# A change to a kernel

A Trainium2 kernel in raw Bass. Each change is traced through the code before it is run; then its result is given, and at the end why.

## The inputs

From the reference program:

~~~python
D_MODEL = 2048
BATCH = 1
SEQ = 512
DEPTH = 1
DEC_BATCH = 8
DEC_SEQ = 16
PAST_LEN = 128
CHUNK = 64
N_PREV_CHUNKS = 8
BAND_PAST = N_PREV_CHUNKS * CHUNK
BAND = BAND_PAST + CHUNK
C_CONV = D_MODEL // 2
C_ATTN = D_MODEL - C_CONV
HEAD_DIM = 64
N_HEADS = C_ATTN // HEAD_DIM
CONV_WIDTH = 31
REL_CLIP = 256
N_KEYS = 128
N_EXPERTS = N_KEYS * N_KEYS
PEER_HEADS = 8
PEER_TOPK = 16
D_KEY = 256
D_HALF = D_KEY // 2
PEER_BLOCK = 128
N_IN = 2 * C_CONV + 3 * C_ATTN
EPS = 1e-6
kernel_name = 'hybrid_conv_bandattn_peer_stream_step'
_drawn_inputs = setup_inputs
def setup_inputs(seed: int = 0) -> dict:
    key = jax.random.key(seed)
    ks = jax.random.split(key, 24)
    f32 = jnp.float32
    def nrm(k, shape, s):
        return s * jax.random.normal(k, shape, f32)
    cache_len = min(BAND_PAST, PAST_LEN)
    return {
        'x_prompt': nrm(ks[0], (BATCH, SEQ, D_MODEL), 1.0),
        'x_sample': nrm(ks[1], (DEC_BATCH, DEC_SEQ, D_MODEL), 1.0),
        'c_prompt': nrm(ks[2], (BATCH, D_MODEL), 1.0),
        'c_sample': nrm(ks[3], (DEC_BATCH, D_MODEL), 1.0),
        'cache_conv': nrm(ks[4], (DEPTH, DEC_BATCH, CONV_WIDTH - 1, C_CONV), 0.5),
        'cache_attn_k': nrm(ks[5], (DEPTH, DEC_BATCH, cache_len, N_HEADS, HEAD_DIM), 1.0),
        'cache_attn_v': nrm(ks[6], (DEPTH, DEC_BATCH, cache_len, N_HEADS, HEAD_DIM), 1.0),
        'norm1_g': 1.0 + nrm(ks[7], (DEPTH, D_MODEL), 0.05),
        'norm2_g': 1.0 + nrm(ks[8], (DEPTH, D_MODEL), 0.05),
        'w_ada': nrm(ks[9], (DEPTH, D_MODEL, 6 * D_MODEL), 0.5 * D_MODEL ** -0.5),
        'b_ada': nrm(ks[10], (DEPTH, 6 * D_MODEL), 0.02),
        'w_in': nrm(ks[11], (DEPTH, D_MODEL, N_IN), D_MODEL ** -0.5),
        'w_dw': nrm(ks[12], (DEPTH, CONV_WIDTH, C_CONV), CONV_WIDTH ** -0.5),
        'b_dw': nrm(ks[13], (DEPTH, C_CONV), 0.02),
        'conv_ln_g': 1.0 + nrm(ks[14], (DEPTH, C_CONV), 0.05),
        'conv_ln_b': nrm(ks[15], (DEPTH, C_CONV), 0.02),
        'rel_bias_table': nrm(ks[16], (DEPTH, N_HEADS, 2 * REL_CLIP + 1), 0.3),
        'w_out': nrm(ks[17], (DEPTH, D_MODEL, D_MODEL), D_MODEL ** -0.5),
        'w_pq': nrm(ks[18], (DEPTH, D_MODEL, PEER_HEADS * D_KEY), D_MODEL ** -0.5),
        'sub_keys': nrm(ks[19], (DEPTH, 2, N_KEYS, D_HALF), D_HALF ** -0.5),
        'u_experts': nrm(ks[20], (DEPTH, N_EXPERTS, D_MODEL), D_MODEL ** -0.5),
        'v_experts': nrm(ks[21], (DEPTH, N_EXPERTS, D_MODEL), 0.5),
        'final_g': 1.0 + nrm(ks[22], (D_MODEL,), 0.05),
    }
def setup_inputs(seed=0):
    import zlib
    import numpy as np
    out = dict(_drawn_inputs(seed))
    spreads = {}
    factors = {'norm2_g': 2.868,
     'b_dw': 6.945,
     'conv_ln_g': 5.151,
     'conv_ln_b': 8.0,
     'rel_bias_table': 4.572}
    for name, (base, spread) in spreads.items():
        noise = np.random.default_rng([zlib.crc32(name.encode()), seed]).standard_normal(out[name].shape)
        drawn = base * np.exp(spread * noise) if base else spread * noise
        out[name] = __import__('jax').numpy.asarray(drawn.astype(out[name].dtype))
    for name, factor in factors.items():
        out[name] = (out[name] * factor).astype(out[name].dtype)
    return out
~~~

## The kernel

This version passes the check below. Parts that the changes do not touch are left out, as marked.

~~~python
import concourse.bass as bass
from concourse import mybir
from contextlib import ExitStack
def hybrid_encoder_step(nc, ins, outs):
    F32 = mybir.dt.float32
    U32 = mybir.dt.uint32
    ALU = mybir.AluOpType
    ACT = mybir.ActivationFunctionType
    AX = mybir.AxisListType
    P = 128
    D = 2048
    KT = D // P
    CC = 1024
    CT = CC // P
    NB, NS = 8, 16
    TP = 4
    T = TP + 1
    NP = TP * P
    NT = T * P
    NCND = 1 + NB
    WID = 31
    CTX = WID - 1
    NH, DH = 16, 64
    EXT = 640
    XLEN = NP + P - 1
    NPH, TOPK, NKEY = 8, 16, 128
    NG = T * NPH
    EPS = 1e-6
    NEG = -1e30
    BW = 256
    NEXP = NKEY * NKEY
    NRING = 4
    NU = 4
    NV = 2
    PW = 512
    PAIR = 2 * P
    NDENSE = 4
    ctx = ExitStack()
    with ctx:
        def sem(name):
            return ctx.enter_context(nc.semaphore(name))
        R0 = ctx.enter_context(nc.sbuf_tensor("R0", [P, NRING * KT * BW], F32))
        RB = ctx.enter_context(nc.sbuf_tensor("RB", [P, 2 * T * D + 12400], F32))
        MS = ctx.enter_context(nc.sbuf_tensor("MS", [P, 3776], F32))
        PB = [ctx.enter_context(nc.psum_tensor(f"bank{i}", [P, 512], F32)) for i in range(8)]
        R2 = T * D
        R3 = RB[:, 2 * T * D:]
        def r12(a, n, p=P):
            return RB[0:p, a:a + n]
        ms_at = [0]
        def misc(n):
            ms_at[0] += n
            return MS[:, ms_at[0] - n:ms_at[0]]
        ring = R0[:, :].rearrange("p (s k n) -> p s k n", s=NRING, k=KT)
        ident = misc(P)
        mean_w = misc(P)
# ... lines 57 to 64 left out
        sm = misc(64)
        skT = misc(2 * NKEY).rearrange("p (h n) -> p h n", h=2)
        VS = misc(1280)
        part = sm[:, 24:44].rearrange("p (t c) -> p t c", c=4)
# ... lines 69 to 79 left out
        junk1 = R3[:, T * D:T * D + D]
        ccx = RB[0:120, 2 * T * D + T * D:2 * T * D + T * D + 2 * CC].rearrange("p (h n) -> p h n", h=2)
        hT = r12(0, KT * NT).rearrange("p (k n) -> p k n", k=KT)
        cat = r12(R2, KT * NT).rearrange("p (k n) -> p k n", k=KT)
        UPW, USW = CTX + NP, CTX + NS
        uP = R3[:, 0:CT * UPW].rearrange("p (c n) -> p c n", c=CT)
        uS = R3[:, CT * UPW:CT * (UPW + NB * USW)].rearrange("p (c b n) -> p c b n", c=CT, b=NB)
        UEND = CT * (UPW + NB * USW)
# ... lines 88 to 90 left out
        ost = r12(0, 4096).rearrange("p (b n) -> p b n", b=4)
        sP = r12(0, 4096).rearrange("p (b i n) -> p b i n", b=2, i=TP)
        uC = r12(4096, CC).rearrange("p (c n) -> p c n", c=CT)
        pT = r12(4096, 1536)
# ... lines 95 to 103 left out
        g1b = R3[:, 8192:12288].rearrange("p (b n) -> p b n", b=2)
        otmp = VS[:, 0:512].rearrange("p (b n) -> p b n", b=2)
        A2 = R3[:, 0:2 * D].rearrange("p (b n) -> p b n", b=2)
        B2 = R3[:, 2 * D:4 * D].rearrange("p (b n) -> p b n", b=2)
        n2g = B2[:, 0]
        h2T = r12(R2, KT * NT).rearrange("p (k n) -> p k n", k=KT)
        q2s = VS.rearrange("p (b n) -> p b n", b=2)
        S = R3[:, 0:T * D].rearrange("p (t r n) -> p t r n", t=T, r=16)
        wq = [R0[:, 8192 + i * D:8192 + (i + 1) * D].rearrange("p (k n) -> p k n", k=KT) for i in range(4)]
        ux = [R0[:, i * D:(i + 1) * D] for i in range(NU)]
        Sc = R0[:, 4 * D:5 * D]
        h2c = R0[:, 5 * D:6 * D]
        vring = [R0[:, 6 * D + i * D:6 * D + (i + 1) * D] for i in range(NV)]
        oneh = [R0[:, 6 * D + i * 1024:6 * D + (i + 1) * 1024].rearrange("p (o k n) -> p o k n", o=2, k=4) for i in range(4)]
        acc = Sc
        W = RB[:, 0:NKEY * PAIR].rearrange("p (i t) -> p i t", i=NKEY)
        x1r = [RB[:, 0:D], RB[:, D:2 * D], RB[:, 6 * D:7 * D]]
        g2b, fgb, g2s = RB[:, 2 * D:3 * D], RB[:, 3 * D:4 * D], RB[:, 7 * D:8 * D]
        accd = [RB[:, 4 * D:5 * D], RB[:, 5 * D:6 * D]]
        tk_at = [P]
        def tk(n):
            tk_at[0] += n
            return MS[:, tk_at[0] - n:tk_at[0]]
        ms_top = ms_at[0] - 1280
        MT = MS[:, ms_top:]
        expert = [tk(P).bitcast(U32) for _ in range(2)]
        dots = [tk(P) for _ in range(2)]
        first, second, weight = ([tk(P), tk(P), MT[:, i * P:(i + 1) * P]] for i in range(3))
        turned = [MT[:, (3 + 3 * i) * P:(6 + 3 * i) * P].rearrange("p (o t) -> p o t", o=3) for i in range(2)]
        iota_row = MT[:, 9 * P:10 * P]
        tv2, ti2, tf2 = tk(32), tk(32).bitcast(U32), tk(32)
# ... lines 135 to 137 left out
        taf, tbf, tef = (tk(16) for _ in range(3))
        tsum, trc = tk(8), tk(8)
        iota_u, iota_f = tk(16).bitcast(U32), tk(16)
        fin = tk(16)
        assert ms_at[0] <= 3776 and tk_at[0] <= P * 3 + 256 + 512 + 256 + 64 + 256 + 256 + 144 + 64
        assert ms_top + 10 * P <= 3776
        mod_d = nc.dram_tensor("mod_scratch", (NCND, 6 * D), F32)
        ext_d = nc.dram_tensor("ext_scratch", (NH, P, EXT), F32)
        biasC_d = nc.dram_tensor("biasC_scratch", (NH, P, P), F32)
        x1_d = nc.dram_tensor("x1_scratch", (T, P, D), F32)
        h2_d = nc.dram_tensor("h2_scratch", (T, P, D), F32)
        S_d = nc.dram_tensor("keyscore_scratch", (T, P, D), F32)
        def rows(t, p, n, off=0):
            return bass.AP(tensor=t, offset=off, ap=[*p, [1, n]])
        xp = ins["x_prompt"].rearrange("o (t p) n -> (o t) p n", p=P)
        xs = ins["x_sample"].rearrange("b s n -> (b s) n")
        kvo = {}
        for kind in "kv":
            kvo[kind, 0] = outs[f"new_{kind}_prompt"].rearrange("l o (t p) h d -> (l o t) p (h d)", p=P)
            kvo[kind, 1] = outs[f"new_{kind}_sample"].rearrange("l b s h d -> (l b s) (h d)")
        kcache = ins["cache_attn_k"].rearrange("l b k h d -> k (l b) (h d)")
        vcache = ins["cache_attn_v"].rearrange("l b k h d -> k (l b) (h d)")
        yp = outs["y_prompt"].rearrange("o (t p) n -> (o t) p n", p=P)
        ys = outs["y_sample"].rearrange("b s n -> (b s) n")
        u_tab = ins["u_experts"].rearrange("l e n -> (l e) n")
        v_tab = ins["v_experts"].rearrange("l e n -> (l e) n")
        wv = {n: ins[n].rearrange("l (k p) n -> p (l k) n", p=P) for n in ("w_ada", "w_in", "w_out", "w_pq")}
        w_in_s = [sem(f"weights_{j}") for j in range(NRING)]
# ... lines 166 to 195 left out
        v_in = [sem(f"v_rows_{i}") for i in range(NU)]
        v_piece = [sem(f"v_rows_dense_{i}") for i in range(NV)]
        s_iota, s_row = sem("iota"), sem("iota_row_u")
        idx_rdy, dots_done, v_used = sem("idx_ready"), sem("dots"), sem("v_used")
        sub_rdy, exp_rdy, gel_rdy, w_rdy = sem("gate_logits"), sem("gate_exp"), sem("gelu"), sem("weights_ready")
        S_free = sem("keyscores_free")
        tr_done, tr_read = sem("picks_turned"), sem("turned_copied")
        oh_rdy, oh_used, w_read = sem("onehots"), sem("onehots_used"), sem("W_copied")
        vp_used, acc_read = sem("v_piece_used"), sem("dense_read")
        s_x1t = [sem(f"x1_saved_{t}") for t in range(T)]
        s_n2, s_A2 = sem("n2g_in"), sem("A2_ready")
        s_h2s, s_Ss = sem("h2_saved"), sem("keyscores_saved")
        s_h2in, s_Sin = sem("h2_in"), sem("keyscores_in")
        s_fin, s_fin2, s_y, s_yst = sem("final_in"), sem("final_in_last"), sem("y_ready"), sem("y_stored")
        f_v, f_r = sem("f_var"), sem("f_sqrt")
        s_dve = sem("dve_chain")
        dve_passed, pool_passed = sem("dve_passed"), sem("pool_passed")
        class Chain:
            def __init__(self, eng, s):
                self.eng, self.s, self.n, self.base = eng, s, 0, 0
            def mark(self, ins):
                ins.then_inc(self.s, 1)
                self.n += 1
            def sync(self):
                self.eng.wait_ge(self.s, self.base + self.n)
            def link(self, ins):
                self.mark(ins)
                self.sync()
        def loop(eng, ch, n0, n1, per, body):
            at = ch.n
            with eng.Fori(n0, n1) as i:
                ch.base = (i - n0) * per if n0 else i * per
                body(i)
                assert ch.n - at == per, (ch.n - at, per)
            ch.base, ch.n = 0, at + per * (n1 - n0)
        NM1, NM = 2 * D // BW, 6 * D // BW
        ring_adj = [16 * (n - 14) for n in (8, 8, 20, 20)]
        block = ctx.enter_context(nc.Block())
        @block.sync
        def _(sp):
            def load(name, j, col):
                sp.dma_start(ring[:, j], wv[name][:, :, bass.ds(col, BW)]).then_inc(w_in_s[j], 16)
            for j in range(NRING):
                load("w_ada", j, j * BW)
            with sp.Fori(1, NM1 // 4) as it:
                for j in range(NRING):
                    sp.wait_ge(mod_done, it * 4 + (j - 3))
                    load("w_ada", j, it * (4 * BW) + j * BW)
            for j in range(2):
# ... lines 245 to 249 left out
            def beside(w, b, more):
                for a in range(2, 6 if more else 4):
                    sp.wait_ge(mod_done, w * 4 + (NM1 + a - 1))
                    load("w_ada", 2 + a % 2, w * (4 * BW) + (NM1 + a) * BW)
                if more:
                    sp.wait_ge(z_done, w * 2 + 2)
                    load("w_in", b, w * BW + 2 * BW)
# ... lines 257 to 278 left out
            def load_pq(n):
                sp.dma_start(wq[n % 4], wv["w_pq"][:, :, n * P:(n + 1) * P]).then_inc(w_q[n % 4], 16)
# ... lines 281 to 288 left out
                sp.dma_start(h2_d[t], x1[:, t]).then_inc(s_h2s, 16)
            for n in range(4, 2 * NPH):
                sp.wait_ge(q_done, n - 3)
                load_pq(n)
            sp.wait_ge(s_se, 2 * NPH)
            for t in range(2, T):
                sp.dma_start(S_d[t], S[:, t]).then_inc(s_Ss, 16)
            sp.wait_ge(q_done, 2 * NPH)
            sp.wait_ge(s_h2s, 16 * 3)
            sp.dma_start(h2c, h2_d[2]).then_inc(s_h2in, 16)
            sp.wait_ge(s_Ss, 16 * 3)
            sp.dma_start(Sc, S_d[2]).then_inc(s_Sin, 16)
            def finals(pair):
                for i in range(2):
                    sp.dma_start(x1r[i], x1_d[2 * pair + i]).then_inc(s_fin, 16)
                sp.dma_start(g2b, rows(mod_d, [[0, P]], D, 5 * D)).then_inc(s_fin, 16)
                sp.dma_start(fgb, rows(ins["final_g"].tensor, [[0, P]], D)).then_inc(s_fin, 16)
            for pair in range(2):
                sp.wait_ge(oh_used, 64 * (pair + 1))
                for i in range(NKEY):
                    if i >= NV:
                        sp.wait_ge(vp_used, NKEY * pair + i - NV + 1)
                    if i == 68:
                        finals(pair)
                        if pair == 1:
                            sp.dma_start(x1r[2], x1_d[TP]).then_inc(s_fin2, 16)
                            for b in range(NB):
                                sp.dma_start(g2s[NS * b:NS * b + NS],
                                             rows(mod_d, [[0, NS]], D, (1 + b) * 6 * D + 5 * D)).then_inc(s_fin2, 16)
                    sp.dma_start(vring[i % NV], v_tab[i * P:(i + 1) * P, :]).then_inc(v_piece[i % NV], 16)
                if pair == 0:
                    for i in range(2):
                        sp.wait_ge(s_y, i + 1)
                        sp.dma_start(yp[i], x1r[i]).then_inc(s_yst, 16)
            sp.wait_ge(s_y, 3)
            sp.dma_start(ys, x1r[2]).then_inc(s_yst, 16)
            for i in range(2):
                sp.wait_ge(s_y, 4 + i)
                sp.dma_start(yp[2 + i], x1r[i]).then_inc(s_yst, 16)
            sp.wait_ge(s_yst, 16 * T)
        @block.gpsimd
        def _(pool):
            ch = Chain(pool, s_pool)
            dma = pool.dma_start
            dma(cnd[0:1, :], ins["c_prompt"]).then_inc(s_small, 16)
            dma(cnd[1:NCND, :], ins["c_sample"]).then_inc(s_small, 16)
# ... lines 335 to 339 left out
            dma(ext[:, 255:EXT - 1], ins["rel_bias_table"].rearrange("l h n -> (l h) n")[:, 0:384]).then_inc(s_small, 16)
            dma(mrow, rows(ins["b_ada"].tensor, [[0, NCND]], 2 * D)).then_inc(s_bada, 16)
            dma(mrow2, rows(ins["b_ada"].tensor, [[0, NCND]], 4 * D, 2 * D)).then_inc(s_bada, 16)
            ch.link(pool.memset(ident, 0.0))
            pool.affine_select(out=ident, in_=ident, compare_op=ALU.not_equal, fill=1.0, base=0,
# ... lines 345 to 350 left out
            pool.affine_select(out=bm, in_=bm, compare_op=ALU.is_ge, fill=NEG, base=NS - 1,
                               pattern=[[NS, NB], [0, NS]], channel_multiplier=-1).then_inc(s_const, 1)
            for t in range(TP):
                dma(xt[:, t], xp[t]).then_inc(s_x, 16)
            dma(xt[:, TP], xs).then_inc(s_x, 16)
            dma(outs["new_conv_sample"].rearrange("l b k c -> (l b) k c")[:, 0:CTX - NS, :],
                ins["cache_conv"].rearrange("l b k c -> (l b) k c")[:, NS:CTX, :]).then_inc(s_cso, 16)
# ... lines 358 to 368 left out
            for h in range(NH):
                dma(biasC_d[h].rearrange("(b s) n -> b s n", s=NS),
                    rows(ext_d, [[0, NB], [EXT - 1, NS]], P, h * P * EXT + 383)).then_inc(s_bc, 16)
            pool.wait_ge(mod_free, 4 + NM)
            dma(mod_d[:, 2 * D:], mrow2).then_inc(mod_saved, 16)
            for v in range(4 * T):
                j, t = divmod(v, T)
# ... lines 376 to 378 left out
            for i in range(7):
# ... lines 380 to 386 left out
                else:
                    dma(kvo["k", 0][i - 2] if i < 6 else kvo["k", 1], ost[:, i % 4]).then_inc(s_ost[i % 4], 16)
            for i in range(4):
                pool.wait_ge(s_vst[i], 16 * T)
# ... lines 391 to 394 left out
            def k_cache(hp):
                if hp >= 2:
                    pool.wait_ge(kct_T, hp - 1)
                dma(kC[:, hp % 2], kcache[:, :, hp * P:(hp + 1) * P]).then_inc(s_kc[hp % 2], 16)
            def values(hp):
                pb, cs = hp % 2, slice(hp * P, (hp + 1) * P)
                if hp >= 2:
                    pool.wait_ge(pv_done, 2 * (hp - 1))
                dma(vP[:, pb, 0:TP], kvo["v", 0].rearrange("t p n -> p t n")[:, :, cs]).then_inc(s_hp[pb], 16)
                dma(vP[:, pb, TP], kvo["v", 1][:, cs]).then_inc(s_hp[pb], 16)
                dma(vC[:, pb], vcache[:, :, cs]).then_inc(s_hp[pb], 16)
            k_cache(0)
            for h in range(NH):
                hp, b = divmod(h, 2)
                if h >= 2:
                    pool.wait_ge(sc_read, h - 1)
                dma(biasP[:, b], rows(ext_d, [[EXT - 1, P]], 512, h * P * EXT + 127)).then_inc(s_b[b], 16)
                dma(biasC[:, b], biasC_d[h]).then_inc(s_b[b], 16)
                if b == 0 and h + 2 < NH:
# ... lines 414 to 418 left out
            for t in range(TP):
                dma(x1[:, t], xp[t]).then_inc(s_x5, 16)
            dma(x1[:, TP], xs).then_inc(s_x5, 16)
            def spread(dst, chunk, s):
                dma(dst(0), rows(mod_d, [[0, P]], D, chunk * D)).then_inc(s, 16)
                for b in range(NB):
                    dma(dst(1)[NS * b:NS * b + NS], rows(mod_d, [[0, NS]], D, (1 + b) * 6 * D + chunk * D)).then_inc(s, 16)
            pool.wait_ge(mod_saved, 16)
            spread(lambda b: g1b[:, b], 2, s_g1)
            pool.wait_ge(s_lnx, 1)
            spread(lambda b: A2[:, b], 4, s_m2)
            dma(n2g, rows(ins["norm2_g"].tensor, [[0, P]], D)).then_inc(s_n2, 16)
            pool.wait_ge(s_A2, 2)
            spread(lambda b: B2[:, b], 3, s_m2)
            for t in range(T):
                pool.wait_ge(o_free, 4 + 35 + t + 1)
                dma(x1_d[t], x1[:, t]).then_inc(s_x1t[t], 16)
            pool.wait_ge(s_h2E, 4 * T)
            pool.iota(iota_u, pattern=[[1, TOPK]], base=0, channel_multiplier=0).then_inc(s_iota, 1)
            def gather(dst, table, T_, c, signal):
                pool.sem_inc(pool_passed, 1)
                pool.indirect_dma_start(dst, None, table,
                                        bass.IndirectOffsetOnAxis(ap=expert[T_ % 2][:, c:c + 1], axis=0)).then_inc(signal, 16)
            pool.wait_ge(o_done, 40)
            for g in range(NG):
                pool.wait_ge(idx_rdy, g + 1)
                if g == 8:
                    pool.wait_ge(s_se, 2 * NPH)
                    pool.iota(iota_row.bitcast(U32), pattern=[[1, NKEY]], base=0, channel_multiplier=0).then_inc(s_row, 1)
                for s in range(TOPK):
                    n = g * TOPK + s
# ... lines 450 to 464 left out
        def _(pe):
            def tr(out, in_, k):
                return pe.transpose(out, in_, ident[0:k, 0:k])
# ... lines 468 to 480 left out
            pe.wait_ge(s_setE, 6)
            def modulate(n, b, slot):
                pe.wait_ge(mod_free, n + 1)
                for k in range(KT):
                    g = k % 4
                    m = pe.matmul(PB[4 + b][32 * g:32 * g + NCND, 0:BW], cT[:, k, :],
                                  ring[:, slot, k, :], start=(k < 4), stop=(k >= KT - 4))
                m.then_inc(mod_done, 1)
# ... lines 489 to 513 left out
            def project(srcs, weights, par, signal):
                for k in range(KT):
                    w = weights[:, k]
                    for i, src in enumerate(srcs):
                        m = pe.matmul(PB[2 * par + i][:, 0:src.shape[-1]], w, src[:, k],
                                      start=(k == 0), stop=(k == KT - 1))
                m.then_inc(signal, 1)
# ... lines 521 to 558 left out
            def pair_keys(hp):
                b = hp % 2
                pe.wait_ge(s_kc[b], 16 * (hp // 2 + 1))
                if hp == 0:
                    pe.wait_ge(s_oE, 7)
                else:
                    pe.wait_ge(kct_E, hp)
                    if hp >= 2:
                        pe.wait_ge(pt_read, 2 * hp - 2)
                for s in range(NB):
                    t = tr(PB[3 + s // 4][:, (s % 4) * P:(s % 4 + 1) * P], kC[:, b, s], P)
                t.then_inc(kct_T, 1)
# ... lines 571 to 631 left out
            def channel_sum(banks, src, wait, used):
                for c in range(CT):
                    if wait is not None:
                        pe.wait_ge(wait, c + 1)
                    pe.matmul(PB[banks][:, 0:NP], mean_w, src(c)[:, 0:NP], start=(c == 0), stop=(c == CT - 1))
                    m = pe.matmul(PB[banks + 1][:, 0:P], mean_w, src(c)[:, NP:NT], start=(c == 0), stop=(c == CT - 1))
                    if used is not None:
                        m.then_inc(used, 1)
                return m
# ... lines 641 to 671 left out
            def key_scores(n):
                b = n % 2
                pe.wait_ge(q_read, n + 1)
                if n >= 2:
                    pe.wait_ge(s_se, n - 1)
                for t in range(TP):
                    pe.matmul(PB[4 + 2 * b][:, t * P:(t + 1) * P], q2s[:, b, t * P:(t + 1) * P], skT[:, n % 2],
                              start=True, stop=True)
                pe.matmul(PB[5 + 2 * b][:, 0:P], q2s[:, b, NP:NT], skT[:, n % 2], start=True, stop=True).then_inc(s_s, 1)
# ... lines 681 to 692 left out
            def turn_picks(t):
                pe.wait_ge(w_rdy, t + 1)
                if t == 0:
                    pe.wait_ge(s_se, 16)
                for o, src in enumerate((first, second, weight)):
                    m = tr(PB[4 + t % 2][:, o * P:(o + 1) * P], src[t % 3], P)
                m.then_inc(tr_done, 1)
            def scatter_tokens(t):
                for q in range(P // 4):
                    n = t * (P // 4) + q
                    pe.wait_ge(oh_rdy, n + 1)
                    if n >= 4:
                        pe.wait_ge(w_read, n - 3)
                    for k in range(4):
                        m = pe.matmul(PB[n % 4][:, k * P:(k + 1) * P], oneh[n % 4][:, 1, k], oneh[n % 4][:, 0, k],
                                      start=True, stop=True)
                    m.then_inc(oh_used, 1)
            def dense(pair):
                pe.wait_ge(w_read, 64 * (pair + 1))
                for i in range(NKEY):
                    pe.wait_ge(v_piece[i % NV], 16 * ((pair * NKEY + i) // NV + 1))
                    for h in range(2):
                        for q in range(4):
                            x = pe.matmul(PB[4 * h + q][:, :], W[:, i, h * P:(h + 1) * P],
                                          vring[i % NV][:, q * PW:(q + 1) * PW], start=(i == 0), stop=(i == NKEY - 1))
                    x.then_inc(vp_used, 1)
            for pair in range(2):
                if pair:
                    pe.wait_ge(acc_read, 8 * pair)
                for t in (2 * pair, 2 * pair + 1):
                    turn_picks(t)
                    scatter_tokens(t)
                dense(pair)
        @block.scalar
        def _(act):
            A = nc.scalar.activation
            act.wait_ge(s_small, 16 * 9)
# ... lines 730 to 773 left out
            for i in range(7):
                n = CTX if i == 0 else P
                act.wait_ge(s_oT, i + 1)
                if i >= 4:
                    act.wait_ge(s_ost[i % 4], 16 * NB if i % 4 == 1 else 16)
                A(ost[0:n, i % 4, 0:512], PB[4 + 2 * (i % 2)][0:n, :], ACT.Copy)
                A(ost[0:n, i % 4, 512:1024], PB[5 + 2 * (i % 2)][0:n, :], ACT.Copy).then_inc(s_oE, 1)
            def copy_pT(h):
                act.wait_ge(pt_ready, h + 1)
                if h >= 1:
                    act.wait_ge(pv_done, h)
                for i in range(3):
                    m = A(pT[:, i * 512:(i + 1) * 512], PB[3 + i][:, :], ACT.Copy)
                m.then_inc(pt_read, 1)
# ... lines 788 to 830 left out
            def score_copy(n):
                b = n % 2
                act.wait_ge(s_s, n + 1)
                A(S[:, 0:TP, n], PB[4 + 2 * b][:, :].rearrange("p (t n) -> p t n", t=TP), ACT.Copy)
                A(S[:, TP, n], PB[5 + 2 * b][:, 0:P], ACT.Copy).then_inc(s_se, 1)
            for n in range(16):
                act.wait_ge(q_done, n + 1)
# ... lines 838 to 844 left out
            def gate_exp(t):
                act.wait_ge(sub_rdy, t + 1)
                A(weight[t % 3], weight[t % 3], ACT.Exp).then_inc(exp_rdy, 1)
            def gelu(t):
                act.wait_ge(dots_done, P * (t + 1))
                A(dots[t % 2], dots[t % 2], ACT.Gelu_apprx_tanh).then_inc(gel_rdy, 1)
            def copy_turned(t):
                act.wait_ge(tr_done, t + 1)
                A(turned[t % 2], PB[4 + t % 2][:, 0:3 * P].rearrange("p (o t) -> p o t", o=3), ACT.Copy).then_inc(tr_read, 1)
            def keep_W(t):
                for q in range(P // 4):
                    n = t * (P // 4) + q
                    at = (t % 2) * P + 4 * q
                    act.wait_ge(oh_used, n + 1)
                    A(W[:, :, at:at + 4], PB[n % 4][:, :].rearrange("p (t i) -> p i t", t=4), ACT.Copy).then_inc(w_read, 1)
            def load_scores(t):
                act.wait_ge(S_free, t - 2)
                act.dma_start(Sc, S_d[t]).then_inc(s_Sin, 16)
            def load_h2(t):
                act.wait_ge(dots_done, P * t)
                act.dma_start(h2c, h2_d[t]).then_inc(s_h2in, 16)
            def tile_sqrt(n, w):
                act.wait_ge(f_v, n + 1)
                A(fin[:, 4:4 + w], fin[:, 2:2 + w], ACT.Sqrt).then_inc(f_r, 1)
# ... lines 869 to 874 left out
            act.wait_ge(s_Ss, 16 * 3)
            keep_W(0)
            copy_turned(1)
            keep_W(1)
            load_scores(3)
            gate_exp(2)
            gelu(2)
            load_h2(3)
            load_scores(4)
            gate_exp(3)
            gelu(3)
            load_h2(4)
            tile_sqrt(0, 2)
            copy_turned(2)
            act.wait_ge(s_yst, 16 * 2)
            keep_W(2)
            copy_turned(3)
            keep_W(3)
            gate_exp(4)
            gelu(4)
            tile_sqrt(1, 1)
            tile_sqrt(2, 2)
        @block.vector
        def _(dve):
            ch = Chain(dve, s_dve)
            V = nc.vector
            STT, TT, TS, CP = V.scalar_tensor_tensor, V.tensor_tensor, V.tensor_scalar, V.tensor_copy
            def refine(r, v, t):
                ch.link(TT(t, r, r, ALU.mult))
                ch.link(TT(t, t, v, ALU.mult))
                ch.link(TS(t, t, -0.5, 1.5, ALU.mult, ALU.add))
                return TT(r, r, t, ALU.mult)
            dve.sem_inc(mod_free, 4)
            dve.sem_inc(o_free, 4)
            dve.wait_ge(s_small, 16 * 9)
            CP(ext[:, 0:255], ext[:, 255:256].to_broadcast([NH, 255])).then_inc(s_setE, 1)
            V.memset(ext[:, EXT - 1:EXT], 0.0).then_inc(s_setE, 1)
            dve.wait_ge(s_setT, 3)
            CP(prmT[:, 0:40], PB[4][:, 0:40]).then_inc(s_setE, 1)
            CP(wdT[:, :, 0:WID], PB[5][:, 0:256].rearrange("p (c k) -> p c k", k=32)[:, :, 0:WID]).then_inc(s_setE, 1)
            CP(skT, PB[6][:, 0:256].rearrange("p (h n) -> p h n", h=2)).then_inc(s_setE, 1)
            dve.wait_ge(s_setT, 4)
            CP(cT, PB[7][:, 0:9 * KT].rearrange("p (k c) -> p k c", c=9)).then_inc(s_setE, 1)
            dve.wait_ge(s_setE, 6)
            dve.wait_ge(s_bada, 32)
            def modulated(n, m, b):
                dve.wait_ge(mod_done, n + 1)
                for g in range(4):
                    t = TT(m, PB[4 + b][32 * g:32 * g + NCND, 0:BW], m, ALU.add)
                    if g < 3:
                        ch.link(t)
                t.then_inc(mod_free, 1)
            def first_blocks(it):
                for j in range(4):
                    modulated(it * 4 + j, mrow[:, bass.ds(it * (4 * BW) + j * BW, BW)], j)
# ... lines 930 to 1024 left out
            def head_out(h):
                hp, b = divmod(h, 2)
                r = slice(DH * b, DH * b + DH)
                dve.wait_ge(pv_done, h + 1)
                CP(cat[r, CT + hp, 0:NP], PB[6][r, :])
                CP(cat[r, CT + hp, NP:NT], PB[7][r, 0:P]).then_inc(pv_read, 1)
            def head_norm(h):
                b = h % 2
                dve.wait_ge(ex_ready, h + 1)
                ch.link(V.reciprocal(esum[:, b], esum[:, b]))
                for i in range(4):
                    s = sP[:, b, i, 384 - P * i:512]
                    TS(s, s, esum[:, b, i:i + 1], None, ALU.mult)
                TS(sS[:, b], sS[:, b], esum[:, b, 4:5], None, ALU.mult).then_inc(p_ready, 1)
            def pair_queries(hp):
                CP(qXd, cat[:, CT + hp, NP:NT].rearrange("p (b s) -> p b s", s=NS)).then_inc(s_qx, 1)
            dve.wait_ge(s_bn, 16 * NB)
            dve.wait_ge(s_const, 3)
            dve.wait_ge(s_q0, 1)
            for i in range(4):
                dve.wait_ge(s_ost[i], 16 * (9 if i == 1 else 1 if i == 3 else 2))
            pair_queries(0)
            for h in range(NH + 2):
# ... lines 1048 to 1055 left out
            for c in range(CT):
                TT(cat[:, c, 0:NP], cat[:, c, 0:NP], PB[0][:, :], ALU.subtract)
                TT(cat[:, c, NP:NT], cat[:, c, NP:NT], PB[1][:, 0:P], ALU.subtract).then_inc(s_xc, 1)
            dve.wait_ge(s_ysq_used, CT)
            v, r, t = q2s[:, 0], q2s[:, 1], R3[:, 0:NT]
# ... lines 1061 to 1067 left out
            for c in range(CT):
                TT(cat[:, c], cat[:, c], r, ALU.mult).then_inc(s_lnx, 1)
            dve.wait_ge(s_x5, 16 * T)
            dve.wait_ge(s_g1, 16 * (1 + NB))
# ... lines 1072 to 1074 left out
            def residual(it, v0, v1):
                for v in range(v0, v1):
                    j, t = divmod(v, T)
                    dve.wait_ge(o_done, it * 20 + (v + 1))
                    g = g1f[:, bass.ds(it * 1024 + ((0 if t < TP else D) + j * BW), BW)]
                    xx = x1f[:, bass.ds(it * 1024 + (t * D + j * BW), BW)]
                    ch.link(TT(otmp[:, v % 2], PB[v % 4][:, 0:BW], g, ALU.mult))
                    TT(xx, xx, otmp[:, v % 2], ALU.add).then_inc(o_free, 1)
            def norm_tile(t):
                b = 0 if t < TP else 1
# ... lines 1085 to 1093 left out
                ch.link(STT(out=x1[:, t], in0=x1[:, t], scalar=r, in1=A2[:, b], op0=ALU.mult, op1=ALU.mult))
                TT(x1[:, t], x1[:, t], B2[:, b], ALU.add).then_inc(s_h2, 1)
            residual(0, 0, 4 * T)
            dve.wait_ge(s_m2, 16 * (1 + NB))
# ... lines 1098 to 1110 left out
            def settle():
                ch.sync()
                dve.sem_inc(dve_passed, 1)
            def choose(g, k):
# ... lines 1115 to 1183 left out
                else:
                    CP(expert[t % 2][:, at], tef).then_inc(idx_rdy, 1)
            def weigh_picks(t, k):
                w = weight[t % 3]
                w3 = w.rearrange("p (h s) -> p h s", s=TOPK)
                ch.sync()
                if k == 0:
                    dve.wait_ge(exp_rdy, t + 1)
                    ch.mark(V.tensor_reduce(tsum, w3, AX.X, ALU.add))
                elif k == 1:
                    ch.mark(V.reciprocal(trc, tsum))
                elif k == 2:
                    ch.mark(TT(w3, w3, trc.unsqueeze(2).to_broadcast([P, NPH, TOPK]), ALU.mult))
                else:
                    dve.wait_ge(gel_rdy, t + 1)
                    TT(w, w, dots[t % 2], ALU.mult).then_inc(w_rdy, 1)
            def one_hots(n):
                t, q = divmod(n, P // 4)
                if q == 0:
                    dve.wait_ge(tr_read, t + 1)
                if n >= 4:
                    dve.wait_ge(oh_used, n - 3)
                for k in range(4):
                    c = 4 * q + k
                    TS(oneh[n % 4][:, 1, k], iota_row, turned[t % 2][:, 1, c:c + 1], None, ALU.is_equal)
                    m = TS(oneh[n % 4][:, 0, k], iota_row, turned[t % 2][:, 0, c:c + 1], turned[t % 2][:, 2, c:c + 1],
                           ALU.is_equal, ALU.mult)
                m.then_inc(oh_rdy, 1)
            def norm_rows(n, tiles, sums):
                w = len(tiles)
                for i, x in enumerate(tiles):
                    ch.mark(V.tensor_tensor_reduce(sums[i], x, x, 1.0, 0.0, ALU.mult, ALU.add, fin[:, i:i + 1]))
                ch.sync()
                ch.link(TS(fin[:, 2:2 + w], fin[:, 0:w], 1.0 / D, EPS, ALU.mult, ALU.add))
                dve.sem_inc(f_v, 1)
                dve.wait_ge(f_r, n + 1)
                ch.link(V.reciprocal(fin[:, 6:6 + w], fin[:, 4:4 + w]))
                ch.link(refine(fin[:, 6:6 + w], fin[:, 2:2 + w], fin[:, 8:8 + w]))
                for i, x in enumerate(tiles):
                    STT(out=x, in0=x, scalar=fin[:, 6 + i:7 + i], in1=fgb, op0=ALU.mult, op1=ALU.mult).then_inc(s_y, 1)
            def dense_out(pair):
                dve.wait_ge(vp_used, NKEY * (pair + 1))
                dve.wait_ge(s_fin, 64 * (pair + 1))
                for h in range(2):
                    for q in range(4):
                        at = slice(q * PW, (q + 1) * PW)
                        TT(accd[h][:, at], PB[4 * h + q][:, :], g2b[:, at], ALU.mult).then_inc(acc_read, 1)
                dve.wait_ge(acc_read, 8 * (pair + 1))
                for h in range(2):
                    ch.mark(TT(x1r[h], x1r[h], accd[h], ALU.add))
                ch.sync()
                norm_rows(2 * pair, x1r[0:2], accd)
            def period(g):
                t, h = divmod(g, NPH)
                if h == 0 and t >= 2:
                    dve.wait_ge(s_h2in, 16 * (t - 1))
                for s in range(TOPK):
                    n = g * TOPK + s
                    u = ux[n % NU]
                    dve.wait_ge(u_in[n % NU], 16 * (n // NU + 1))
                    V.tensor_tensor_reduce(u, u, x1[:, t] if t < 2 else h2c, 1.0, 0.0, ALU.mult, ALU.add,
                                           dots[t % 2][:, h * TOPK + s:h * TOPK + s + 1]).then_inc(dots_done, 1)
                    if g >= 1 and g + 1 < NG and s < 2:
                        choose(g + 1, 16 + s)
                    if g + 2 < NG:
                        choose(g + 2, s)
                    if h == 0 and t >= 1 and s < 4:
                        weigh_picks(t - 1, s)
                    if g == 9 and s == 0:
                        dve.wait_ge(s_row, 1)
                        ch.mark(CP(iota_row, iota_row.bitcast(U32)))
                    if t in (2, 4) and h < 2:
                        for b in range(2):
                            one_hots(32 * (t - 2 + h) + 2 * s + b)
            dve.wait_ge(s_h2E, 4 * T)
            dve.wait_ge(s_iota, 1)
            ch.link(CP(iota_f, iota_u))
            for g in range(2):
                for k in range(18):
                    choose(g, k)
            for g in range(NG):
                if g == 32:
                    dense_out(0)
                period(g)
            for k in range(4):
                weigh_picks(TP, k)
            ch.link(V.memset(acc, 0.0))
            for p in range(NPH * TOPK):
                dve.wait_ge(v_in[p % NU], 16 * (p // NU + 1))
                if p == 0:
                    dve.wait_ge(w_rdy, T)
                else:
                    dve.wait_ge(v_used, p)
                STT(out=acc, in0=ux[p % NU], scalar=weight[TP % 3][:, p:p + 1], in1=acc,
                    op0=ALU.mult, op1=ALU.add).then_inc(v_used, 1)
            dve.wait_ge(s_fin2, 16 * (1 + NB))
            dve.wait_ge(s_fin, 128)
            dve.wait_ge(v_used, NPH * TOPK)
            ch.link(TT(acc, acc, g2s, ALU.mult))
            ch.link(TT(x1r[2], x1r[2], acc, ALU.add))
            norm_rows(1, [x1r[2]], [acc])
            dense_out(1)
_INS = ["x_prompt", "x_sample", "c_prompt", "c_sample", "cache_conv", "cache_attn_k", "cache_attn_v", "norm1_g",
        "norm2_g", "w_ada", "b_ada", "w_in", "w_dw", "b_dw", "conv_ln_g", "conv_ln_b", "rel_bias_table", "w_out",
        "w_pq", "sub_keys", "u_experts", "v_experts", "final_g"]
_OUTS = [("y_prompt", (1, 512, 2048)), ("y_sample", (8, 16, 2048)), ("new_conv_prompt", (1, 1, 30, 1024)),
         ("new_k_prompt", (1, 1, 512, 16, 64)), ("new_v_prompt", (1, 1, 512, 16, 64)),
         ("new_conv_sample", (1, 8, 30, 1024)), ("new_k_sample", (1, 8, 16, 16, 64)),
         ("new_v_sample", (1, 8, 16, 16, 64))]
def kernel(**inputs):
    import numpy as _np
    import concourse.bacc as _bacc
    from concourse import mybir as _mybir
    from concourse.bass_utils import run_bass_kernel_spmd as _run
    nc = _bacc.Bacc("TRN2", target_bir_lowering=False, num_devices=1)
    arrays, ins, outs = {}, {}, {}
    for name in _INS:
        a = _np.ascontiguousarray(inputs[name])
        arrays[f"in_{name}"] = a
        ins[name] = nc.dram_tensor(f"in_{name}", a.shape, _mybir.dt.from_np(a.dtype), kind="ExternalInput").ap()
    for name, shape in _OUTS:
        outs[name] = nc.dram_tensor(f"out_{name}", shape, _mybir.dt.float32, kind="ExternalOutput").ap()
    hybrid_encoder_step(nc, ins, outs)
    r = _run(nc, [arrays], core_ids=[0])
    return tuple(r.results[0][f"out_{name}"] for name, _ in _OUTS)
~~~

## The check

Each version is built for the chip and then run in the instruction-level simulator with its race detector on. The run must end, and the outputs must be finite and agree with the reference within bounds. A version can fail by a data race, a semaphore race, a deadlock, NaN or inf, wrong values, a read of memory that it has not written, or a refusal by the build. The simulator fills memory that was never written with NaN and refuses most reads of bytes that still belong to an earlier tile. The race detector takes semaphore waits and drains, with what follows from them, as order. Queue order serves between TensorE's matmuls and transposes, except in the row-tile case below; on another engine it does not order a compute instruction's write after an earlier compute instruction's read, whatever the distance. It also counts as data races, when nothing orders them, two engines on one PSUM bank and 32-partition quadrant, reads included; two matmuls from different row tiles of one tiling mode into one bank and quadrant; and two Pool instructions in which different Q7 cores both read or both write the same 16 partitions, the cores being counted from each operand's start partition. A wait on an engine's compute instruction covers its earlier compute instructions. Most reads of SBUF or PSUM bytes last written under another tensor's name are refused, padding included.

## Change 1, to the kernel above

~~~diff
--- before.py
+++ after.py
@@ -31,7 +31,9 @@
     NEXP = NKEY * NKEY
     NRING = 4
     NU = 4
-    NV = 2
+    NV = 4
+    VLATE = 18
+    DRAIN = 34
     PW = 512
     PAIR = 2 * P
     NDENSE = 4
@@ -113,13 +115,14 @@
         ux = [R0[:, i * D:(i + 1) * D] for i in range(NU)]
         Sc = R0[:, 4 * D:5 * D]
         h2c = R0[:, 5 * D:6 * D]
-        vring = [R0[:, 6 * D + i * D:6 * D + (i + 1) * D] for i in range(NV)]
+        vring = [R0[:, 6 * D:7 * D], R0[:, 7 * D:8 * D], RB[:, 0:D], RB[:, D:2 * D]]
+        kept = [RB[:, i * D:(i + 1) * D] for i in range(2, 4)]
         oneh = [R0[:, 6 * D + i * 1024:6 * D + (i + 1) * 1024].rearrange("p (o k n) -> p o k n", o=2, k=4) for i in range(4)]
         acc = Sc
         W = RB[:, 0:NKEY * PAIR].rearrange("p (i t) -> p i t", i=NKEY)
-        x1r = [RB[:, 0:D], RB[:, D:2 * D], RB[:, 6 * D:7 * D]]
-        g2b, fgb, g2s = RB[:, 2 * D:3 * D], RB[:, 3 * D:4 * D], RB[:, 7 * D:8 * D]
-        accd = [RB[:, 4 * D:5 * D], RB[:, 5 * D:6 * D]]
+        g2b, fgb, g2s = (RB[:, i * D:(i + 1) * D] for i in range(2, 5))
+        x1r = [RB[:, i * D:(i + 1) * D] for i in range(5, 8)]
+        accd = [RB[:, i * D:(i + 1) * D] for i in range(8, 10)]
         tk_at = [P]
         def tk(n):
             tk_at[0] += n
@@ -147,6 +150,7 @@
         x1_d = nc.dram_tensor("x1_scratch", (T, P, D), F32)
         h2_d = nc.dram_tensor("h2_scratch", (T, P, D), F32)
         S_d = nc.dram_tensor("keyscore_scratch", (T, P, D), F32)
+        acc_d = nc.dram_tensor("acc_scratch", (2, P, D), F32)
         def rows(t, p, n, off=0):
             return bass.AP(tensor=t, offset=off, ap=[*p, [1, n]])
         xp = ins["x_prompt"].rearrange("o (t p) n -> (o t) p n", p=P)
@@ -206,7 +210,8 @@
         s_n2, s_A2 = sem("n2g_in"), sem("A2_ready")
         s_h2s, s_Ss = sem("h2_saved"), sem("keyscores_saved")
         s_h2in, s_Sin = sem("h2_in"), sem("keyscores_in")
-        s_fin, s_fin2, s_y, s_yst = sem("final_in"), sem("final_in_last"), sem("y_ready"), sem("y_stored")
+        s_fin, s_fin2, s_x1l = sem("final_in"), sem("final_in_sample"), sem("x1_last_in")
+        s_y, s_yst, s_acc = sem("y_ready"), sem("y_stored"), sem("acc_saved")
         f_v, f_r = sem("f_var"), sem("f_sqrt")
         s_dve = sem("dve_chain")
         dve_passed, pool_passed = sem("dve_passed"), sem("pool_passed")
@@ -229,6 +234,18 @@
                 assert ch.n - at == per, (ch.n - at, per)
             ch.base, ch.n = 0, at + per * (n1 - n0)
         NM1, NM = 2 * D // BW, 6 * D // BW
+        def v_slot(pair, i):
+            if i < VLATE:
+                slot, use = i % 2, i // 2
+            else:
+                slot = (i - VLATE + 2) % 4
+                use = (i - VLATE) // 4 + (VLATE // 2 if slot < 2 else 0)
+            per = (NKEY - VLATE) // 4 + (1 if (slot - 2) % 4 < (NKEY - VLATE) % 4 else 0) + (VLATE // 2 if slot < 2 else 0)
+            return slot, 16 * (pair * per + use + 1)
+        def v_free(i):
+            if i < VLATE:
+                return i - 1
+            return 8 * (i - VLATE + 1) if i < VLATE + 2 else i - 3
         ring_adj = [16 * (n - 14) for n in (8, 8, 20, 20)]
         block = ctx.enter_context(nc.Block())
         @block.sync
@@ -298,28 +315,36 @@
             sp.dma_start(h2c, h2_d[2]).then_inc(s_h2in, 16)
             sp.wait_ge(s_Ss, 16 * 3)
             sp.dma_start(Sc, S_d[2]).then_inc(s_Sin, 16)
-            def finals(pair):
-                for i in range(2):
-                    sp.dma_start(x1r[i], x1_d[2 * pair + i]).then_inc(s_fin, 16)
+            def finals():
                 sp.dma_start(g2b, rows(mod_d, [[0, P]], D, 5 * D)).then_inc(s_fin, 16)
                 sp.dma_start(fgb, rows(ins["final_g"].tensor, [[0, P]], D)).then_inc(s_fin, 16)
+                for i in range(2):
+                    sp.dma_start(x1r[i], x1_d[i]).then_inc(s_fin, 16)
+                    sp.dma_start(accd[i], acc_d[i]).then_inc(s_fin, 16)
+                sp.dma_start(x1r[2], x1_d[TP]).then_inc(s_fin2, 16)
+                for b in range(NB):
+                    sp.dma_start(g2s[NS * b:NS * b + NS],
+                                 rows(mod_d, [[0, NS]], D, (1 + b) * 6 * D + 5 * D)).then_inc(s_fin2, 16)
             for pair in range(2):
-                sp.wait_ge(oh_used, 64 * (pair + 1))
+                if pair == 1:
+                    for i in range(2):
+                        sp.wait_ge(acc_read, 4 * (i + 1))
+                        sp.dma_start(acc_d[i], kept[i]).then_inc(s_acc, 16)
                 for i in range(NKEY):
-                    if i >= NV:
-                        sp.wait_ge(vp_used, NKEY * pair + i - NV + 1)
-                    if i == 68:
-                        finals(pair)
-                        if pair == 1:
-                            sp.dma_start(x1r[2], x1_d[TP]).then_inc(s_fin2, 16)
-                            for b in range(NB):
-                                sp.dma_start(g2s[NS * b:NS * b + NS],
-                                             rows(mod_d, [[0, NS]], D, (1 + b) * 6 * D + 5 * D)).then_inc(s_fin2, 16)
-                    sp.dma_start(vring[i % NV], v_tab[i * P:(i + 1) * P, :]).then_inc(v_piece[i % NV], 16)
-                if pair == 0:
-                    for i in range(2):
-                        sp.wait_ge(s_y, i + 1)
-                        sp.dma_start(yp[i], x1r[i]).then_inc(s_yst, 16)
+                    if i < 2:
+                        sp.wait_ge(oh_used, 64 * pair + 62 + 2 * i)
+                    else:
+                        sp.wait_ge(vp_used, NKEY * pair + v_free(i))
+                    slot, _ = v_slot(pair, i)
+                    sp.dma_start(vring[slot], v_tab[i * P:(i + 1) * P, :]).then_inc(v_piece[slot], 16)
+                    if pair == 1 and i == 84:
+                        finals()
+            for i in range(2):
+                sp.wait_ge(s_y, i + 1)
+                sp.dma_start(yp[i], x1r[i]).then_inc(s_yst, 16)
+            for i in range(2):
+                sp.wait_ge(s_yst, 32)
+                sp.dma_start(x1r[i], x1_d[2 + i]).then_inc(s_x1l, 16)
             sp.wait_ge(s_y, 3)
             sp.dma_start(ys, x1r[2]).then_inc(s_yst, 16)
             for i in range(2):
@@ -710,11 +735,12 @@
             def dense(pair):
                 pe.wait_ge(w_read, 64 * (pair + 1))
                 for i in range(NKEY):
-                    pe.wait_ge(v_piece[i % NV], 16 * ((pair * NKEY + i) // NV + 1))
+                    slot, landed = v_slot(pair, i)
+                    pe.wait_ge(v_piece[slot], landed)
                     for h in range(2):
                         for q in range(4):
                             x = pe.matmul(PB[4 * h + q][:, :], W[:, i, h * P:(h + 1) * P],
-                                          vring[i % NV][:, q * PW:(q + 1) * PW], start=(i == 0), stop=(i == NKEY - 1))
+                                          vring[slot][:, q * PW:(q + 1) * PW], start=(i == 0), stop=(i == NKEY - 1))
                     x.then_inc(vp_used, 1)
             for pair in range(2):
                 if pair:
@@ -884,14 +910,14 @@
             gate_exp(3)
             gelu(3)
             load_h2(4)
-            tile_sqrt(0, 2)
             copy_turned(2)
-            act.wait_ge(s_yst, 16 * 2)
+            act.wait_ge(s_acc, 32)
             keep_W(2)
             copy_turned(3)
             keep_W(3)
             gate_exp(4)
             gelu(4)
+            tile_sqrt(0, 2)
             tile_sqrt(1, 1)
             tile_sqrt(2, 2)
         @block.vector
@@ -1221,18 +1247,32 @@
                 ch.link(refine(fin[:, 6:6 + w], fin[:, 2:2 + w], fin[:, 8:8 + w]))
                 for i, x in enumerate(tiles):
                     STT(out=x, in0=x, scalar=fin[:, 6 + i:7 + i], in1=fgb, op0=ALU.mult, op1=ALU.mult).then_inc(s_y, 1)
-            def dense_out(pair):
-                dve.wait_ge(vp_used, NKEY * (pair + 1))
-                dve.wait_ge(s_fin, 64 * (pair + 1))
+            def drain():
+                dve.wait_ge(vp_used, NKEY)
+                for h in range(2):
+                    for q in range(4):
+                        CP(kept[h][:, q * PW:(q + 1) * PW], PB[4 * h + q][:, :]).then_inc(acc_read, 1)
+            def first_pair_out():
+                dve.wait_ge(s_fin, 16 * 6)
+                for h in range(2):
+                    ch.mark(TT(accd[h], accd[h], g2b, ALU.mult))
+                ch.sync()
+                for h in range(2):
+                    ch.mark(TT(x1r[h], x1r[h], accd[h], ALU.add))
+                ch.sync()
+                norm_rows(0, x1r[0:2], accd)
+            def last_pair_out():
+                dve.wait_ge(vp_used, NKEY * 2)
                 for h in range(2):
                     for q in range(4):
                         at = slice(q * PW, (q + 1) * PW)
-                        TT(accd[h][:, at], PB[4 * h + q][:, :], g2b[:, at], ALU.mult).then_inc(acc_read, 1)
-                dve.wait_ge(acc_read, 8 * (pair + 1))
+                        ch.mark(TT(accd[h][:, at], PB[4 * h + q][:, :], g2b[:, at], ALU.mult))
+                ch.sync()
+                dve.wait_ge(s_x1l, 32)
                 for h in range(2):
                     ch.mark(TT(x1r[h], x1r[h], accd[h], ALU.add))
                 ch.sync()
-                norm_rows(2 * pair, x1r[0:2], accd)
+                norm_rows(2, x1r[0:2], accd)
             def period(g):
                 t, h = divmod(g, NPH)
                 if h == 0 and t >= 2:
@@ -1252,9 +1292,12 @@
                     if g == 9 and s == 0:
                         dve.wait_ge(s_row, 1)
                         ch.mark(CP(iota_row, iota_row.bitcast(U32)))
-                    if t in (2, 4) and h < 2:
+                    if g in (16, 17):
                         for b in range(2):
-                            one_hots(32 * (t - 2 + h) + 2 * s + b)
+                            one_hots(32 * (g - 16) + 2 * s + b)
+                    if g in (DRAIN, DRAIN + 1):
+                        for b in range(2):
+                            one_hots(64 + 32 * (g - DRAIN) + 2 * s + b)
             dve.wait_ge(s_h2E, 4 * T)
             dve.wait_ge(s_iota, 1)
             ch.link(CP(iota_f, iota_u))
@@ -1262,8 +1305,8 @@
                 for k in range(18):
                     choose(g, k)
             for g in range(NG):
-                if g == 32:
-                    dense_out(0)
+                if g == DRAIN:
+                    drain()
                 period(g)
             for k in range(4):
                 weigh_picks(TP, k)
@@ -1276,13 +1319,13 @@
                     dve.wait_ge(v_used, p)
                 STT(out=acc, in0=ux[p % NU], scalar=weight[TP % 3][:, p:p + 1], in1=acc,
                     op0=ALU.mult, op1=ALU.add).then_inc(v_used, 1)
+            first_pair_out()
             dve.wait_ge(s_fin2, 16 * (1 + NB))
-            dve.wait_ge(s_fin, 128)
             dve.wait_ge(v_used, NPH * TOPK)
             ch.link(TT(acc, acc, g2s, ALU.mult))
             ch.link(TT(x1r[2], x1r[2], acc, ALU.add))
             norm_rows(1, [x1r[2]], [acc])
-            dense_out(1)
+            last_pair_out()
 _INS = ["x_prompt", "x_sample", "c_prompt", "c_sample", "cache_conv", "cache_attn_k", "cache_attn_v", "norm1_g",
         "norm2_g", "w_ada", "b_ada", "w_in", "w_dw", "b_dw", "conv_ln_g", "conv_ln_b", "rel_bias_table", "w_out",
         "w_pq", "sub_keys", "u_experts", "v_experts", "final_g"]
~~~

### Trace

1. The hunks in diff order.
 - NV becomes 4; VLATE = 18 and DRAIN = 34 are new.
 - `vring` has slots 0, 1 in R0 at 6D and 7D, and slots 2, 3 in RB at 0 and D. `kept` is RB 2D..4D. `g2b`, `fgb`, `g2s` are RB 2D..5D, `x1r` 5D..8D, `accd` 8D..10D.
 - `acc_d` is a DRAM scratch of (2, P, D).
 - Semaphores `s_x1l` and `s_acc` are added, and `v_piece` has four members.
 - `v_slot` and `v_free` give slot, landed count and free count.
 - SP: stores of `kept`, new load waits, `finals()` once at pair 1, i == 84, and later y stores with reloads of x1r[0:2].
 - PE: `dense` uses `v_slot`.
 - ACT: `tile_sqrt(0, 2)` moves to the end, and the wait on `s_yst` becomes `s_acc` 32.
 - DVE: `dense_out` splits into `drain`, `first_pair_out`, `last_pair_out`. One-hots of pair 1 move to g = 34, 35.

2. Are the counts of `v_slot` right? For i < 18, slot 0 takes i = 0, 2..16, nine uses, and slot 1 the same. For i = 18, 19, 20, 21, `(i - VLATE + 2) % 4` gives 2, 3, 0, 1. i = 20 has use 2//4 + 9 = 9, the tenth load of slot 0. i = 22 has slot 2, use 1. i = 124 has slot 0, use 26 + 9 = 35. i = 127 has slot 3, use 27. `per`: 110//4 = 27, and 110 % 4 = 2, so slots 2 and 3 get 28 and slots 0 and 1 get 27 + 9 = 36. The sum 36+36+28+28 = 128 matches, and pair 1 starts at 16*(per+1).

3. Is a slot reloaded too early? i = 2..17 wait `i - 1`: the matmuls of i-2 are done. i = 20 waits 17, so i = 16 (slot 0) is done; i = 21 waits 18, so 17 is done. i = 22 waits 19, so 18 is done. From there i-3 covers i-4. Each reload thus follows PE's wait on the previous load of that slot, so two DMAs never share one `v_piece` in flight.

4. Slots 2 and 3 lie on W. Column i of W is RB i*256..i*256+256, so RB 0..2048 is columns 0..7 and 2048..4096 is 8..15. i = 18 waits 8 and i = 19 waits 16, each with the pair's base of 128. Columns 0..7 and 0..15 respectively are consumed by then. Matmuls from i = 18 read W from RB 4608 up. No overlap remains.

5. The first two loads. `oneh[0]`, `oneh[1]` fill R0 6D..7D and `oneh[2]`, `oneh[3]` fill 7D..8D. i = 0 waits `oh_used` 62 (n = 60, 61 done) and i = 1 waits 64. In pair 1 the values are 126 and 128, with n = 124, 125 in oneh[0], oneh[1]. n = 62, 63 may still be read while slot 0 loads, in the other half. The counts also come after PE's `dense(0)` in pair 1, so the old slot contents are dead.

6. Drain at g = 34. `drain` waits `vp_used` 128, then eight copies move PB[0..7] to RB 2D..4D, W columns 16..31, all read by then. VectorE may read PSUM and write SBUF in fp32. Which other engine could be on those banks? PE's next writes follow `pe.wait_ge(acc_read, 8 * pair)`; ACT's next PSUM read is `copy_turned(2)`, after `tr_done` 3. ACT's last was `keep_W(1)`, before `dense(0)`. All eight banks are exclusive.

7. Saving `kept`. SP waits `acc_read` 4 then 8, which are copies 0..3 and 4..7 in DVE order, and stores each half. ACT waits `s_acc` 32, the full total of two DMAs, before `keep_W(2)` rewrites W. The same chain (vp_used 128, acc_read, s_acc) covers the old slots 2 and 3 and all old W reads.

8. Does pair 1's scatter deadlock? `one_hots(64)` at g = 34 waits `tr_read` 3. PE `turn_picks(2)` needs acc_read 8 (before period 34) and w_rdy 3 (weigh at g = 24). ACT reaches `copy_turned(2)` after `gelu(3)` (dots_done 512, end of g = 31) and `load_h2(4)`. g = 32 needs `gel_rdy` 4 and `s_h2in` 48, both ahead of `copy_turned(2)` on ACT. ACT then waits only on SP's stores, which need the finished pair 0 loop. That loop needs PE alone.

9. g = 35: `one_hots(96)` waits `tr_read` 4. ACT must finish `keep_W(2)`, needing oh_used 96, whose one-hots 64..95 were all issued in g = 34. PE `turn_picks(3)` needs w_rdy 4, given in g = 32. Indices: g = 34 gives 64..95, g = 35 gives 96..127; g = 16, 17 give 0..63 as before. `oneh` shares bytes with vring[0], vring[1], and `drain` already waited for the last matmul of pair 0. Tile 4's picks go to slot 1 of three, while tiles 2 and 3 sit in slots 2 and 0, so the later turning loses nothing. `choose` is partly left out and no changed line touches its buffers.

10. The moved `tile_sqrt(0, 2)`. `first_pair_out` runs after the v accumulation, which needs `w_rdy` 5 and therefore `gelu(4)`, which ACT issues first. The order of f_v is 0, 1, 2 on both sides: norm_rows 0, 1, 2. No cycle. The removed `s_yst` wait guarded old x1r under W; x1r is no longer loaded in pair 0.

11. `finals()` follows the load of i = 84, whose wait is 128 + 81, so matmuls 0..80 are done. Its highest target is accd, RB to 10D = 20480, column 79. Slots 2 and 3 end at 2D, below g2b. The reads of `acc_d` come after s_acc through ACT, w_read, PE and vp_used; the same chain frees `kept` for g2b and fgb. s_fin gets 2 + 4 = 6 increments of 16, and the wait is 96. s_fin2 gets 9 and the wait is 144.

12. DVE tail. `first_pair_out` multiplies accd by g2b, syncs, adds to x1r, syncs, and norm_rows(0) overwrites accd after that sync. Its last STTs read `fin[:, 6:8]` and signal only s_y. Does norm_rows(1) overwrite fin too early, as queue order does not cover a write after a read? Between them stands `ch.link(TT(acc, acc, g2s, ALU.mult))`, whose wait covers the earlier instructions. Before norm_rows(2) two `ch.sync()` calls stand after later marked TTs. Closed.

13. Reload of x1r[0:2]. SP waits s_y 1 and 2, stores both, waits s_yst 32 (both complete), then loads x1_d[2], x1_d[3]. DVE waits s_x1l 32, the total. The s_y signals come from the last DVE users of x1r, so the loads are ordered after reads and writes. ys waits s_y 3, and yp[2+i] waits 4 + i. The total s_yst is 80 = 16*T.

14. `last_pair_out` writes accd after vp_used 256; its earlier accesses are covered by the syncs of norm_rows(0). One PSUM and one SBUF input per TT is legal. g2b still holds the prompt gate, and every row sum is formed as before, so values stay the same.

15. Semaphores grow by four; the whole count cannot be formed, but the growth is small. SBUF allocation is unchanged. Parts of Pool's gather loop are left out; no printed removed semaphore (`s_y` in pair 0, `s_fin` 128) has a use there that can be seen.

16. No fault was found. The riskiest new access is slots 2 and 3 loaded over live W; it closes with `return 8 * (i - VLATE + 1) if i < VLATE + 2 else i - 3`, together with `act.wait_ge(s_acc, 32)` before W is refilled. The forecast is a pass, with the remaining doubt in unseen lines.

Verdict before the run: it passes the check (chance of passing: 88 in 100).

### Result

The version passed the check. It also gave the right result on a Trainium2 chip.

## Why change 1 passed

A near version failed with a data race:

~~~text
RaceCondition: Single-core race (core 0)
WRITE(R0) without proper synchronization with prior op READ(R0) that updates acc_saved to 16, but this WRITE only waited on acc_saved >= 0. The prior op is SDMA packets on HWDGE queue of SP (qSPDynamicHW) engines 0,1,2,3,4,5,6,7,8,9,10,11,12,13,14,15 (#228 on engine 0).
Prior Instruction I-563 :  SP DMACopy wait:S[dense_read]>=4 out=[dt.float32@acc_scratch_set:[[2048, 128], [1, 2048]]] in=[dt.float32@R0_set+12288:[[16384, 128], [1, 2048]]] queue=qSPDynamicHW mode=Copy oob_is_err=True cce_op=AluOpType.bypass single_packet=False ant_dge_precooked=True  update:S[acc_saved]+=16
[cut]
~~~

From that version to this one:

~~~diff
--- before.py
+++ after.py
@@ -117,5 +117,5 @@
         h2c = R0[:, 5 * D:6 * D]
         vring = [R0[:, 6 * D:7 * D], R0[:, 7 * D:8 * D], RB[:, 0:D], RB[:, D:2 * D]]
-        kept = vring[0:2]
+        kept = [RB[:, i * D:(i + 1) * D] for i in range(2, 4)]
         oneh = [R0[:, 6 * D + i * 1024:6 * D + (i + 1) * 1024].rearrange("p (o k n) -> p o k n", o=2, k=4) for i in range(4)]
         acc = Sc
@@ -327,13 +327,12 @@
                                  rows(mod_d, [[0, NS]], D, (1 + b) * 6 * D + 5 * D)).then_inc(s_fin2, 16)
             for pair in range(2):
-                if pair == 0:
-                    sp.wait_ge(oh_used, 64)
-                else:
+                if pair == 1:
                     for i in range(2):
                         sp.wait_ge(acc_read, 4 * (i + 1))
                         sp.dma_start(acc_d[i], kept[i]).then_inc(s_acc, 16)
-                    sp.wait_ge(s_acc, 32)
                 for i in range(NKEY):
-                    if i >= 2:
+                    if i < 2:
+                        sp.wait_ge(oh_used, 64 * pair + 62 + 2 * i)
+                    else:
                         sp.wait_ge(vp_used, NKEY * pair + v_free(i))
                     slot, _ = v_slot(pair, i)
@@ -913,4 +912,5 @@
             load_h2(4)
             copy_turned(2)
+            act.wait_ge(s_acc, 32)
             keep_W(2)
             copy_turned(3)
~~~

The weakest place is the save of pair 0's drained sums. `sp.dma_start(acc_d[i], kept[i])` may still be reading `kept` when pair 1's scatter starts.

Here `kept` is RB 2D..4D, which is W columns 16..31. The next writer is `keep_W(2)`, and `act.wait_ge(s_acc, 32)` stands before it, the full count of the two stores.

In the near version `kept = vring[0:2]`. The message names the SP DMA that reads R0 at 12288 = 6 × 2048, which is `kept[0]`, after `dense_read` >= 4. Those bytes are also `oneh[0]` and `oneh[1]`. The message cuts off the writer. It is likely DVE's `one_hots(64)` in period 34, whose printed waits are `tr_read` and `oh_used`. SP's own `sp.wait_ge(s_acc, 32)` held only SP's later loads, so it held neither ACT nor DVE.

ACT's new wait comes after `copy_turned(2)`, so it would not hold `one_hots(64)` either. Moving `kept` off R0 removes that race, and the ACT wait guards the new place.

The deciding rule comes from the message and the stated check: a compute engine's write over bytes that an SP DMA reads needs a wait that follows the completion of that DMA. The Trainium skill's DMA page agrees that the full semaphore count is what shows a DMA has finished.

The trace in hindsight. The forecast was right. Step 7 decided it: SP stores each half after `acc_read` 4 and 8, and ACT waits `s_acc` 32 before `keep_W(2)`. Step 6 places `kept` at RB 2D..4D, columns 16..31, and step 9 places `oneh` on the bytes of `vring[0]` and `vring[1]`. Together they keep the one-hots off the bytes being saved, though no step says so outright.

The recounts hold: 36+36+28+28 = 128 loads, 128 + 81 for i = 84, 96 on `s_fin`, 144 on `s_fin2`, 80 on `s_yst`, and four more semaphores.

Step 9 on `choose` and step 15 on the gather loop leaned on left-out lines; the simulator pass and the correct chip run settle those doubts for this version.

To carry over. When a drained result is parked in a reused buffer and saved by DMA, list every engine that next writes those bytes, and check that each is held by the save's full completion count; a wait on the issuing queue alone does not hold the others.
